# A change to a kernel

A Trainium2 kernel in Tile. Each change is traced through the code before it is run; then its result is given, and at the end why.

## The inputs

From the reference program:

~~~python
D_MODEL = 1024
BATCH = 1
SEQ = 1024
DEPTH = 1
N_META = 16
CHUNK = 64
META_PAD = (-N_META) % CHUNK
DN_HEADS = 8
DN_DK = 128
DN_DV = 128
DN_QK = DN_HEADS * DN_DK
DN_VW = DN_HEADS * DN_DV
DN_CONV = 5
SC_WIDTH = 1024
SC_CONV = 3
D_FF = -(-8 * D_MODEL // (3 * 256)) * 256
RMS_EPS = 1e-6
L2_EPS = 1e-6
SPLIT_SIZES = [DN_QK, DN_QK, DN_VW, DN_VW, 2 * DN_HEADS, 2 * DN_HEADS,
               SC_WIDTH, SC_WIDTH, SC_WIDTH, D_MODEL, D_MODEL]
W_IN_COLS = sum(SPLIT_SIZES)
SPLIT_POINTS = list(np.cumsum(SPLIT_SIZES)[:-1].tolist())
kernel_name = "hybrid_deltanet_shortconv_encoder"
_drawn_inputs = setup_inputs
def setup_inputs(seed: int = 0) -> dict:
    key = jax.random.key(seed)
    ks = jax.random.split(key, 20)
    f32 = jnp.float32
    def nrm(k, shape, scale):
        return jax.random.normal(k, shape, f32) * scale
    x = jax.random.normal(ks[0], (BATCH, SEQ, D_MODEL), f32)
    meta_tokens = nrm(ks[1], (N_META, D_MODEL), 1.0)
    norm1_w = 1.0 + nrm(ks[2], (DEPTH, D_MODEL), 0.02)
    w_in = nrm(ks[3], (DEPTH, D_MODEL, W_IN_COLS), D_MODEL ** -0.5)
    dn_conv_w = nrm(ks[4], (DEPTH, DN_CONV, DN_QK * 2 + DN_VW), DN_CONV ** -0.5)
    A_log = jnp.log(jax.random.uniform(ks[5], (DEPTH, 2, DN_HEADS), f32, 1.0, 16.0))
    dt = jnp.exp(jax.random.uniform(ks[6], (DEPTH, 2, DN_HEADS), f32, np.log(1e-3), np.log(1e-1)))
    dt_bias = dt + jnp.log(-jnp.expm1(-dt))
    dn_norm_w = 1.0 + nrm(ks[7], (DEPTH, DN_DV), 0.02)
    sc_conv_w = nrm(ks[8], (DEPTH, SC_CONV, SC_WIDTH), SC_CONV ** -0.5)
    w_branch_dn = nrm(ks[9], (DEPTH, DN_VW, D_MODEL), DN_VW ** -0.5)
    w_branch_sc = nrm(ks[10], (DEPTH, SC_WIDTH, D_MODEL), SC_WIDTH ** -0.5)
    w_out = nrm(ks[11], (DEPTH, D_MODEL, D_MODEL), D_MODEL ** -0.5)
    norm2_w = 1.0 + nrm(ks[12], (DEPTH, D_MODEL), 0.02)
    w_gate_up = nrm(ks[13], (DEPTH, D_MODEL, 2 * D_FF), D_MODEL ** -0.5)
    w_down = nrm(ks[14], (DEPTH, D_FF, D_MODEL), D_FF ** -0.5)
    final_norm_w = 1.0 + nrm(ks[15], (D_MODEL,), 0.02)
    return {"x": x, "meta_tokens": meta_tokens, "norm1_w": norm1_w, "w_in": w_in,
            "dn_conv_w": dn_conv_w, "A_log": A_log, "dt_bias": dt_bias, "dn_norm_w": dn_norm_w,
            "sc_conv_w": sc_conv_w, "w_branch_dn": w_branch_dn, "w_branch_sc": w_branch_sc,
            "w_out": w_out, "norm2_w": norm2_w, "w_gate_up": w_gate_up, "w_down": w_down,
            "final_norm_w": final_norm_w}
def setup_inputs(seed=0):
    import zlib
    import numpy as np
    out = dict(_drawn_inputs(seed))
    spreads = {}
    factors = {'meta_tokens': 3.73,
     'norm1_w': 2.724,
     'dn_norm_w': 29.639,
     'norm2_w': 13.373,
     'final_norm_w': 8.189}
    for name, (base, spread) in spreads.items():
        noise = np.random.default_rng([zlib.crc32(name.encode()), seed]).standard_normal(out[name].shape)
        drawn = base * np.exp(spread * noise) if base else spread * noise
        out[name] = __import__('jax').numpy.asarray(drawn.astype(out[name].dtype))
    for name, factor in factors.items():
        out[name] = (out[name] * factor).astype(out[name].dtype)
    return out
~~~

## The kernel

This version passes the check below. Parts that the changes do not touch are left out, as marked.

~~~python
from contextlib import ExitStack
import concourse.bass as bass
import concourse.tile as tile
from concourse import mybir
from concourse.masks import make_identity
from concourse._compat import with_exitstack
F32 = mybir.dt.float32
F32R = mybir.dt.float32r
I32 = mybir.dt.int32
AF = mybir.ActivationFunctionType
ALU = mybir.AluOpType
PSUM = bass.MemoryType.PSUM
DRAM = bass.MemoryType.DRAM
P = 128
D = 1024
KT = 8
SEQ = 1024
META = 16
L = SEQ + META
C0 = 48
LP = C0 + L
H = 8
NC = 8
# ... lines 24 to 30 left out
def encoder_layer(ctx: ExitStack, tc: tile.TileContext, x, meta, norm1_w, w_in,
# ... lines 32 to 37 left out
    keep = ctx.enter_context(tc.tile_pool(name="keep", bufs=1))
    keep.tile([P, 24], F32, name="pad")
    wp = ctx.enter_context(tc.tile_pool(name="wp", bufs=2))
    ap_ = ctx.enter_context(tc.tile_pool(name="ap", bufs=1))
    ps = ctx.enter_context(tc.tile_pool(name="ps", bufs=3, space=PSUM))
    dr = ctx.enter_context(tc.tile_pool(name="dr", bufs=1, space=DRAM))
    cnt = {"n": 0}
    def uid(s):
        cnt["n"] += 1
        return f"{s}_{cnt['n']}"
    def s4(n=1024):
        return tp.tile([P, 1024], F32, tag="s4", name=uid("s4"), bufs=4)[:, :n]
    def psm():
        return ps.tile([P, 512], F32, tag="m", name=uid("pm"), bufs=3)
# ... lines 52 to 62 stand in the diff
    def transpose(dst, src, n=P):
        nc.tensor.transpose(dst, src, ident[:n, :n])
# ... lines 65 to 68 left out
    def rawtile(shape):
        raw_slots.append(raw_slots.pop(0))
        pool, tag = raw_slots[-1]
        return pool.tile(shape, F32, tag=tag, name=uid("raw"), bufs=1)
    def wtiles(shape):
        return [wp.tile(shape, F32R, tag=g, name=uid(g), bufs=2) for g in ("wh", "wl")]
# ... lines 75 to 109 left out
    def norm_T(t, rs, hn):
# ... lines 111 to 115 left out
        for g in range(2):
            pt = psany().rearrange("p (k t) -> p k t", k=4)
# ... lines 118 to 129 left out
        b22, t1, t2, t3 = (m[:, :, c] for m in m32)
# ... lines 131 to 135 left out
    def turn_T2(c):
        b21h, b21l = (m[:, :, c].bitcast(F32) for m in mov["B21"])
        t2 = m32[2][:, :, c]
# ... lines 139 to 144 left out
    z_d = [dr.tile([P, SEQ], F32, name=f"z_d{i}") for i in range(H)]
    o_d = [dr.tile([P, SEQ], F32, name=f"o_d{i}") for i in range(KT)]
    xn_d = [dr.tile([P, D], F32, name=f"xn_d{i}") for i in range(KT)]
    cols = keep.tile([P, 25], F32, name="cols")
# ... lines 149 to 157 left out
    d1 = ph1.enter_context(tc.tile_pool(name="d1", bufs=1))
# ... lines 159 to 161 left out
    HOP, TOPE, DEP = 200, 370, 127
# ... lines 163 to 165 left out
    T = {"pe": 0.0, "dve": 0.0, "act": 0.0, "pool": 0.0}
    def on(e, ns, ready=0.0):
        T[e] = max(T[e], ready, T["pe"]) + ns
# ... lines 169 to 172 left out
    def V(n, kind=0):
        return on("dve", (68 + 1.042 * n, 130 + 1.042 * n, 130 + 0.52 * n)[kind])
    def A(n):
        return on("act", 144 + 0.834 * n)
    class Job:
        def __init__(self, gen):
            self.gen, self.ready, self.done, self.spent = gen, T["pe"], False, 0.0
        def step(self):
            t0 = T["dve"]
            r = next(self.gen, "end")
            if r == "end":
                self.done = True
# ... lines 185 to 187 left out
    lanes = {"conv": [], "short": [], "fs": [], "norm": []}
    spent = {"conv": 0.0, "short": 0.0, "fs": 0.0, "norm": 0.0}
    def enqueue(lane, gen):
# ... lines 191 to 193 left out
        lanes[lane].append(j)
        return j
    def force(job):
        for q in lanes.values():
            if job in q:
                while not job.done:
# ... lines 200 to 206 stand in the diff
        a, b = (d1.tile([P, 2, L], F32, tag="kq", name=uid("tt"), bufs=3).rearrange("p a t -> p (a t)")[:, :2048]
                .rearrange("p (k t) -> p k t", k=4) for _ in range(2))
# ... lines 209 to 215 left out
        for name, t, terms in (
# ... lines 217 to 220 left out
            for k in (slice(0, 2), slice(2, 4)):
                x0 = terms[0]
                x0 = x0[0](x0[1], k, x0[2]) if isinstance(x0, tuple) else x0[:, k]
                for op, *y in terms[1:]:
                    y = y[0](y[1], k, y[2]) if len(y) == 3 else y[0][:, k]
                    nc.vector.tensor_tensor(out=t[:, k], in0=x0, in1=y, op=op)
                    V(1024)
# ... lines 228 to 230 left out
    def pump():
        while T["dve"] <= T["pe"] + 700:
# ... lines 233 to 245 left out
            if len(cand) > 1 and "short" in cand:
                cand.remove("short")
            k = min(cand, key=lambda q: spent[q])
            T["dve"] = max(now, lanes[k][0].ready)
            spent[k] += lanes[k][0].step() * WEIGHT[k]
            if lanes[k][0].done:
# ... lines 252 to 266 left out
    def row_buffer():
        if len(raws) >= 3:
# ... lines 269 to 275 stand in the diff
            while st_["rows"] < h0 + hn + 4:
                yield max(T["pe"], T["dve"]) + 300
            for t in (0, 1, 3, 4):
                nc.vector.scalar_tensor_tensor(out=acc, in0=raw[:, h0 + t:h0 + t + hn], scalar=wc[:, t, col:col + 1],
                                               in1=acc, op0=ALU.mult, op1=ALU.add)
                V(hn, 1)
                yield T["dve"] + DEP
            nc.scalar.activation(acc, acc, AF.Silu)
            on("act", 0, T["dve"] + HOP)
            t = A(hn)
        yield t
    def u_qkv(h, i, w):
        st_ = heads[h]
# ... lines 289 to 291 left out
        for ci, (t0, n) in enumerate(QUERY if i == 1 else QCH):
            po = psm()
            yield from dense_steps(po, w, hx, t0, n, sweep=(h == i == ci == 0))
            if raw is None:
                if i == 0:
                    while freed < h - 2:
                        T["pe"] += 100
                        yield
                    st_["kq"] = d1.tile([P, 2, L], F32, tag="kq", name=uid("kq"), bufs=3)
                    st_["vT"] = d1.tile([P, L], F32, tag="vT", name=uid("vT"), bufs=2)
                dst = (st_["kq"][:, 0], st_["kq"][:, 1], st_["vT"])[i]
# ... lines 303 to 307 left out
            nc.scalar.activation(dst[:, t0:t0 + n], po[:, :n], AF.Copy, scale=wc[:, 2, col:col + 1])
# ... lines 309 to 311 left out
            if ci == 1:
                job = enqueue("conv", conv_job(raw, dst, col, sub, META if i == 1 else 0))
                raws.append(job)
        key = ("tk", "tq", "tv")[i]
        def watch():
            return job.done
# ... lines 318 to 324 stand in the diff
            for t in range(1, 3):
                nc.vector.scalar_tensor_tensor(out=yc[:, :512], in0=cx[:, 1 + t + 512 * i:1 + t + 512 * i + 512],
                                               scalar=cols[:, 8 * t + j:8 * t + j + 1], in1=yc[:, :512],
                                               op0=ALU.mult, op1=ALU.add)
                V(512, 1)
                yield T["dve"] + DEP
            nc.sync.dma_start(yc_d[j][:, 512 * i:512 * i + 512], yc[:, :512])
    def u_short(j, i, w):
        st_ = shorts[j]
        if i < 2:
            for t0, n in ((14, 322), (336, 320), (656, 384)):
                po = psm()
                yield from dense_steps(po, w, hx, t0, n)
                if "cx" not in st_:
                    st_["cx"] = row_buffer()
                    nc.gpsimd.memset(st_["cx"][:, 1026:1028], 0.0)
                    raws.append(Job(iter(())))
# ... lines 342 to 345 left out
                else:
                    nc.vector.tensor_tensor(out=sl, in0=po[:, :n], in1=sl, op=ALU.mult)
                    V(n)
            if i == 1:
                st_["yc"] = []
                st_["job"] = enqueue("short", short_job(st_["cx"], j, st_["yc"]))
                raws[st_["ri"]] = st_["job"]
# ... lines 353 to 360 stand in the diff
                po = psm()
                yield from dense_steps(po, w, hx, META + 512 * i2, 512)
                yc = ycs[i2]
                nc.vector.tensor_tensor(out=yc, in0=po, in1=yc, op=ALU.mult)
                V(512)
                nc.sync.dma_start(p_d[j][:, 512 * i2:512 * i2 + 512], yc)
    def u_z(h, w):
        for i in range(2):
            po = psm()
            yield from dense_steps(po, w, hx, META + 512 * i, 512)
            th = half_buffer()[:, :512]
            nc.scalar.activation(th, po, AF.Silu)
            A(512)
            nc.sync.dma_start(z_d[h][:, 512 * i:512 * i + 512], th)
# ... lines 375 to 377 left out
    def fs_job(h, fN, fP):
        for j in range(31):
            n = 31 - j
            r = j // 2 + 1
            tm = dn.tile([P, 136], F32, tag="tm", name=uid("tm"), bufs=1)
            tv = tm[:, :r * n].rearrange("p (r i) -> p r i", r=r)
# ... lines 384 to 397 left out
    lock = {"scan": None}
    def take(who):
        while lock["scan"] is not None:
            yield T["pe"] + 100
        lock["scan"] = who
    def g_decay(h, st_):
        st_["exp"] = {}
        PQ = st_["PQ"] = PQs[h % 2]
# ... lines 406 to 409 left out
        def masked(i):
            nc.vector.tensor_tensor(out=PQ[:, i], in0=PQ[:, i], in1=mask2, op=ALU.add)
            V(256)
        arrived = []
        for i0, i1 in ((0, 6), (6, 8)) if h > 1 else ((0, 8),):
            for i in range(i0, i1):
                while h > 1 and heads[h - 2]["steps"] <= i:
                    yield T["pe"] + 100
                arrived.append(fetch(i))
# ... lines 419 to 423 left out
            yield T["dve"] + HOP
            on("act", LOAD)
            for i in range(i0, i1):
                for d, c in enumerate((i, NC - 1 - i)):
                    hd = d * 8 + h
                    nc.scalar.activation(PQ[:, i, d], PQ[:, i, d], AF.Exp, bias=negG2[:, c, hd:hd + 1])
                    st_["exp"][c, d] = on("act", 295)
            on("act", LOAD)
            yield T["act"]
# ... lines 433 to 442 stand in the diff
        def square(src, dst, p=P):
            jk = dn.tile([P, P], F32, tag="jk", name=uid("jk"))
            nc.scalar.activation(jk[:p], src, AF.Square, accum_out=dst)
            return on("act", 400)
        def tok(c2):
            pt = psd().rearrange("p (c a d) -> p c a d", c=2, a=2)
            for c in range(2):
                for a, s in ((0, kT), (1, qT)):
                    transpose(pt[:, c, a], s[:, cs(2 * c2 + c)])
            return pt, pe(4 * 107)
        pt = psd()
        transpose(pt[:, :P], kT[:, 0:P])
        mm(pt[:, P:P + META], kT[:, 0:P], kT[:, 0:META], start=True, stop=True)
# ... lines 456 to 458 left out
        nc.scalar.copy(kn[:, 8], pt[:, :P])
        A(P)
        square(pt[:META, :P], ssk[:META, 8:9], META)
        Nm = dn.tile([META, META], F32, tag="Nm", name=uid("Nm"), bufs=2)
        st_["Nm"] = Nm
        nc.vector.tensor_tensor(out=Nm, in0=pt[:META, P:P + META], in1=Dm[:, h], op=ALU.mult)
        V(META, 1)
        yield max(T["act"], T["dve"])
        for c2 in range(4):
            pt, t = nxt
# ... lines 469 to 494 left out
        NP = st_["NP"] = NPs[h % 2]
        PQ = st_["PQ"]
# ... lines 497 to 501 left out
        for n, c in enumerate(order):
# ... lines 503 to 515 left out
            both = PQf[:, a:b + 1:b - a]
# ... lines 517 to 536 left out
    def g_inv(h, st_):
        NP = st_["NP"]
# ... lines 539 to 554 left out
        yield V(256) - TOPE + DEP
        nc.vector.transpose(fN.rearrange("p i (s x) -> p i s x", s=2),
                            E.rearrange("p d c i -> p i (d c)").unsqueeze(2).broadcast_to([P, 32, 2, 2 * NC]))
        yield V(1024) - TOPE + DEP
        job = enqueue("fs", fs_job(h, fN, fP))
        while not job.done:
            yield T["pe"] + 100
        XT = dn.tile([P, 2, 512], F32, tag="fN", name=uid("XT"))
        Z = XT[:, 0].rearrange("p (d c i) -> p d c i", d=2, c=NC)
        X64 = XT[:, 1].rearrange("p (c i) -> p c i", c=NC)
# ... lines 565 to 567 left out
        yield V(512) - TOPE + DEP
        W = dn.tile([P, 16, 32], F32, tag="fP", name=uid("W")).rearrange("p (d c) i -> p d c i", d=2)
        nc.vector.transpose(W, Z)
        yield V(512) + HOP - TOPE
        yield from take("inv")
        pairs = ((0, 0, 1), (0, 2, 3), (1, 1, 0), (1, 3, 2))
        T2 = dn.tile([P, NC, 32], F32, tag="T2", name=uid("T2"))
        rows_, turned_ = (W, Z), (Z, W)
# ... lines 576 to 582 stand in the diff
        t = pe(1150)
        for d, b in ((0, 2), (0, 3), (1, 0), (1, 1)):
            diag(d, b)
# ... lines 586 to 593 stand in the diff
                if a in (0, 3):
                    mm(px[B(b), c], rows_[d][B(b), d, c], T2[B(b), c], start=True, stop=True)
# ... lines 596 to 600 left out
        nc.vector.tensor_copy(X64[B(1), :, 0:32], px[B(1)])
        nc.vector.tensor_copy(X64[B(2), :, 32:64], px[B(2)])
        t = on("dve", 920)
# ... lines 604 to 615 stand in the diff
        yield pe(1000)
        nc.scalar.mul(T3, pt, -1.0)
        t = A(512)
# ... lines 619 to 625 stand in the diff
        yield pe(1000)
        nc.scalar.copy(NP[lo, :, 0, hi], pp[lo])
        A(512)
# ... lines 629 to 660 stand in the diff
        yield pe(215)
        w = dn.tile([P, P], F32, tag="w0", name=uid("w"))
        nc.vector.tensor_scalar(out=w, in0=bank[:, 0], scalar1=ce[:, 8, 0:1], scalar2=None, op0=ALU.mult)
        yield V(P, 1)
        mm(bank[:, 1], kn[:, 8], w, start=True, stop=True)
        yield pe(215)
        S0 = dn.tile([P, P], F32, tag="S0", name=uid("S"), bufs=2)
        nc.vector.tensor_copy(S0, bank[:, 1])
        yield V(P, 1)
        S = [S0, None]
        seen = set()
        for i in range(NC):
            cd = (i, NC - 1 - i)
            hd = (h, 8 + h)
            act_ = [d for d in range(2) if S[d] is not None]
            near += i == NEAR
            b1, b2 = newbank(), newbank()
            for d in act_:
                mm(b1[:, d], kT[:, cs(cd[d])], S[d], start=True, stop=True)
            t = pe(215 * len(act_))
            for d in act_:
                mm(b2[:, d], qT[:, cs(cd[d])], S[d], start=True, stop=True)
            pe(215 * len(act_))
            yield t
            r0 = [vS[:, cd[0]], vS[:, cd[1]]]
            for d in act_:
                c = cd[d]
                r0[d] = dn.tile([P, P], F32, tag=f"r{d}", name=uid("r0"))
                nc.vector.scalar_tensor_tensor(out=r0[d], in0=b1[:, d], scalar=negEG[:, c, hd[d]:hd[d] + 1], in1=vS[:, c],
# ... lines 690 to 698 stand in the diff
            w = [None, None]
            v2 = [None, None]
            for d in range(2):
                c = cd[d]
                w[d] = dn.tile([P, P], F32, tag=f"w{d}", name=uid("w"))
                nc.scalar.activation(w[d], b1[:, 2 + d], AF.Copy, scale=ce[:, c, d:d + 1])
                t = A(P)
            for d in range(2):
                c = cd[d]
                v2[d] = dn.tile([P, P], F32, tag=f"v2{d}", name=uid("v2"))
                nc.scalar.activation(v2[d], b1[:, 2 + d], AF.Copy, scale=cc[:, c, d:d + 1])
                A(P)
            yield t
            if i < NC - 1:
                for d in range(2):
                    mm(b1[:, d], kn[:, cd[d]], w[d], start=True, stop=True)
                t = pe(430)
            for d in range(2):
                mm(b2[:, 2 + d], PQ[:, i, d], v2[d], start=True, stop=True)
            t2 = pe(430)
            st_["steps"] = i + 1
            if i < NC - 1:
# ... lines 721 to 730 left out
            else:
                freed += 1
                yield t2
            for d in range(2):
# ... lines 735 to 738 left out
                if d not in act_:
                    nc.scalar.copy(oacc[c], b2[:, 2 + d])
                    A(P)
                    continue
                if first:
                    nc.scalar.activation(oacc[c], b2[:, d], AF.Copy, scale=eg)
                    A(P)
                else:
                    nc.vector.scalar_tensor_tensor(out=oacc[c], in0=b2[:, d], scalar=eg, in1=oacc[c],
                                                   op0=ALU.mult, op1=ALU.add)
                    V(P, 1)
                nc.vector.tensor_tensor(out=oacc[c], in0=b2[:, 2 + d], in1=oacc[c], op=ALU.add)
                V(P)
                if not first:
                    jk = dn.tile([P, P], F32, tag="jk", name=uid("jk"))
# ... lines 754 to 759 stand in the diff
            V(9)
# ... lines 761 to 767 stand in the diff
            yield T["pe"] + 300
# ... lines 769 to 787 stand in the diff
                 for h in range(H) for i, off in enumerate((OK, OQ, OV))]
    fill_units = [(OZ + h * P, lambda w, h=h: u_z(h, w), None, None) for h in range(H)]
    fill_units += [(off + j * P, lambda w, j=j, i=i: u_short(j, i, w), None, i)
                   for j in range(8) for i, off in enumerate((OSC, OSX))]
# ... lines 792 to 798 stand in the diff
    def pick():
        mid = fill_units and fill_units[0][3] == 1
        if qkv_units and qkv_ok() and not (mid and qkv_units[0][3] == 2):
            u = qkv_units.pop(0)
        elif fill_units:
# ... lines 804 to 809 left out
    def split_part(u, i):
        u[3][0] = i + 1
        k = slice(4 * (i // 2), 4 * (i // 2) + 4)
        if i % 2:
            nc.vector.tensor_tensor(out=u[1][1][:, k], in0=u[2][:, k], in1=u[1][0][:, k].bitcast(F32), op=ALU.subtract)
            V(512)
        else:
# ... lines 817 to 823 stand in the diff
            ndec += 1
        h = nnorm
        if h < H and ndec and h < scaled_heads + 3 and not norms and all(k in heads[h] and heads[h][k]() for k in ("tk", "tq")):
            norms.append([g_norm(h, heads[h]), T["dve"] + HOP, h])
            nnorm += 1
        h = nmeta
        if h < H and not metas and heads[h].get("Nm_done"):
            metas.append([g_meta(h, heads[h]), T["dve"] + HOP, h])
            nmeta += 1
        h = ninv
# ... lines 834 to 864 stand in the diff
        warm = st.tile([P, 1], F32, name="warm")
        nc.gpsimd.memset(warm, 0.0)
        nc.scalar.activation(warm, warm, AF.Square)
        baT = d1.tile([P, L], F32, tag="vT", name="baT", bufs=2)[:64]
        wba = st.tile([P, KT, 64], F32R, name="wba")
        raw_ba = st.tile([P, KT, 32], F32, name="wba_raw")
        rows = st.tile([P, 2, P], F32, name="rows")
        wc = c1.tile([P, 5, 24], F32, name="wc")
# ... lines 873 to 879 stand in the diff
            if t == 0:
                nc.sync.dma_start(xs[0][:META], meta)
# ... lines 882 to 884 left out
        def root(t):
            p = size(t)
            nc.scalar.activation(jk[:p], xs[t][:p], AF.Square, scale=RD, accum_out=rss[t][:p, 0:1])
# ... lines 888 to 891 left out
                nc.vector.scalar_tensor_tensor(out=xs[t][:p, c], in0=xs[t][:p, c], scalar=rss[t][:p, 1:2], in1=w1row[:p, c],
                                               op0=ALU.mult, op1=ALU.mult)
# ... lines 894 to 900 stand in the diff
        def part(t, g):
            p = size(t)
            cols_ = slice(C0 + P * t, C0 + P * t + p)
            return banks[t, g], high_tiles[g][:, :, cols_], cols_, p
        def highs(t):
            for g in range(2):
                bank, h_, _, p = part(t, g)
                nc.scalar.copy(h_, bank[:, :, :p])
        def lows(t, g):
            bank, h_, cols_, p = part(t, g)
            for i2, l_ in enumerate(low_tiles[g:1 + 2 * g]):
                k2 = slice(2 * i2, 2 * i2 + l_.shape[1])
                nc.vector.tensor_tensor(out=l_[:, :, cols_], in0=bank[:, k2, :p], in1=h_[:, k2].bitcast(F32), op=ALU.subtract)
        def small_gates(ci):
            t0, n = QCH[ci]
            po = psd()
# ... lines 917 to 922 left out
        def steps(g, n=KT):
# ... lines 924 to 969 left out
        pt = psd()
# ... lines 971 to 1021 left out
        steps(gen0)
        for _ in gen0:
# ... lines 1024 to 1028 left out
        steps(gen1)
        for _ in gen1:
            pass
        small_gates(2)
    beta, negG2, negEG, ed, eGl, eG = (c1.tile([P, 9, 16], F32, name=n) for n in ("beta", "negG2", "negEG", "ed", "eGl", "eG"))
    Dm = c1.tile([META, 8, META], F32, name="Dm")
# ... lines 1035 to 1041 stand in the diff
        nc.sync.dma_start(dtb, dt_bias.rearrange("a b c -> a (b c)").broadcast_to([P, 16]))
        nc.sync.dma_start(alg, A_log.rearrange("a b c -> a (b c)").broadcast_to([P, 16]))
        nc.gpsimd.memset(BA, 0.0)
        gcs = [scratch[:, 1008 + 72 * d:1080 + 72 * d].rearrange("p (h c) -> p h c", h=8) for d in range(2)]
        for gc in gcs:
            nc.gpsimd.memset(gc, 0.0)
        pba = psd()
        pbm = psd()
# ... lines 1050 to 1054 left out
        pv = pba.rearrange("p (c a n) -> p c a n", c=8, a=2)
        nc.scalar.copy(BA[:, 0:8], pv[:, :, 0])
        nc.scalar.copy(BA[:META, 8], pbm[:META, 0:32])
        A(512)
        yield T["act"] + HOP
        nc.vector.tensor_tensor(out=BA[:, 0:8], in0=pv[:, :, 1], in1=BA[:, 0:8], op=ALU.add)
# ... lines 1061 to 1095 left out
        for d in range(2):
            pt = psd().rearrange("p (a n) -> p a n", a=4)
# ... lines 1098 to 1109 left out
            pr = psd()
# ... lines 1111 to 1116 left out
        yield T["act"] + HOP
# ... lines 1118 to 1123 left out
        for h in range(H):
            nc.scalar.activation(Dm[:, h], Dm[:, h], AF.Exp, bias=negG2[:META, 8, h:h + 1])
            A(16)
# ... lines 1127 to 1132 stand in the diff
    def tri(m, diag, up):
        nc.gpsimd.memset(m, 1.0)
# ... lines 1135 to 1148 left out
    meta_inv = [dn.tile([P, P], F32, name=f"meta_inv{i}") for i in range(2)]
# ... lines 1150 to 1152 left out
    decs.append([g_gates(), T["pe"], None])
# ... lines 1154 to 1166 left out
        for n_, _ in enumerate(u[0][1](u[1])):
# ... lines 1168 to 1172 left out
        for _ in g:
            pass
    ph1.close()
    tp = ctx.enter_context(tc.tile_pool(name="tp", bufs=1))
    def big(tag, shape, dtype=F32R):
        return tp.tile(shape, dtype, tag=tag, name=uid(tag))
    mg = [None, None]
    lo, hi = slice(0, 512), slice(512, 1024)
    halves = (lo, hi)
# ... lines 1182 to 1192 left out
    def halved(pr, k, n):
# ... lines 1194 to 1196 left out
        h_, l_ = (pool.tile([P, D], F32R, tag=g, name=uid(g), bufs=2 if g[0] == "w" else 1) for g in tags)
# ... lines 1198 to 1202 left out
    def seven(pairs, X, Y, tok, evict, between, moving={}, snap=snap, last_first=False):
        p1s = u2s = p5s = None
        ready = []
        for n, (key, bank, first) in enumerate((("A", X, True), ("B", Y, True), ("C", X, False), ("D", Y, True),
# ... lines 1207 to 1209 left out
            for k in range(4):
                h_, l_ = ready.pop(0) if ready else halved(pairs[key], k, 512 if key in moving else D)
# ... lines 1212 to 1247 left out
    def g_block(d, key, r, c):
        block(L_(d, key), w_gate["b" if d is gb else "a"], r, c)
# ... lines 1250 to 1258 left out
    yc = s4(SEQ)
    nc.sync.dma_start(yc, yc_d[7])
    for i in range(2):
        po = psany()
        dense(po, w, hx, C0 + META + 512 * i, 512)
        nc.vector.tensor_tensor(out=yc[:, halves[i]], in0=po, in1=yc[:, halves[i]], op=ALU.mult)
        front.pop(0)()
    nc.sync.dma_start(p_d[7], yc)
    for f in front:
# ... lines 1268 to 1274 stand in the diff
    def pieces(n=4):
        return [t[:, halves[i]] for t in (s4() for _ in range(n // 2)) for i in range(2)]
    def evict_gate(dst):
        def evict(r, half, bank, plus):
            for t in range(4):
                if plus is None:
# ... lines 1281 to 1283 left out
                    nc.scalar.activation(x_, bank[t], AF.Tanh, scale=0.5)
                else:
                    x_ = plus[t]
                    add(x_, bank[t], x_)
# ... lines 1288 to 1293 stand in the diff
        [[], [lambda: by_two(sub, L_(gb, "F"), L_(gb, "B"), L_(gb, "C"))], [], [], []],
        [[lambda: (new(ga, "E", "b2"), g_block(ga, "E", 1, 0), t_block(ga, "E", "T3"))], [], [], [], []],
# ... lines 1296 to 1301 left out
    during_ga = [
# ... lines 1303 to 1309 left out
         [lambda: by_two(sub, R_(sc, "E"), R_(sc, "C"), R_(sc, "E"))],
         [lambda: by_two(sub, L_(sc, "C"), L_(sc, "C"), L_(sc, "E"))], []],
# ... lines 1312 to 1317 stand in the diff
    def sc_late():
        PF, PG = sc["F"], sc["G"] = pair("ah0"), pair("ah1")
        p_block(PF[:, :, hi], 1, 1)
        block(PG[:, :, lo], w_bsc, 1, 1)
    def gate_half(src, j, half, ths):
        if j % 2 == 0:
            ths.append(s4())
        th = ths[-1][:, halves[j % 2]]
        nc.sync.dma_start(th, src[j][:, halves[half]])
        return th
    def evict_sc(r, half, bank, plus):
        ths = []
        for t in range(4):
            th = gate_half(tb_d, 4 * r + t, half, ths)
            if mg[r] is None:
                mg[r] = big(("mA", "mB")[r], [P, 4, SEQ], F32)
            x_ = bank[t]
            if plus is not None:
                x_ = plus[t]
                add(x_, bank[t], x_)
            nc.vector.scalar_tensor_tensor(out=mg[r][:, t, halves[half]], in0=th, scalar=1.0, in1=x_,
# ... lines 1339 to 1393 left out
    seven(dn_, bank_d, bank_m, (1, 0), evict_dn, during_dn, last_first=True)
# ... lines 1395 to 1483 left out
        for o_, a, b in ((b11, b12, b11), (b12, b22, b12), (b22, b22, b11), (b21, b21, b22)):
# ... lines 1485 to 1500 left out
    def operands(a, b, k):
        nonlocal step, rings, early
        if step < 2:
            h_, l_ = wtiles([P, D])
        elif step < 4:
            if early is None:
                early = big("mB", [P, 4, D])
            h_, l_ = (early[:, 2 * (step - 2) + i] for i in range(2))
        else:
            if rings is None:
                rings = eighths([ap_.tile([P, 4, D], F32R, tag=f"ah{i}", name=f"ring_h{i}") for i in range(2)]), eighths(low([D]))
            h_, l_ = (r[step % 8] for r in rings)
# ... lines 1513 to 1532 left out
    third = stationary1(2)
# ... lines 1534 to 1537 left out
    p1_2 = [tp.tile([P, 512], F32, tag="t2", name=uid("t2"), bufs=2) for _ in range(2)]
# ... lines 1539 to 1562 left out
            a11, a21 = (tp.tile([P, 512], F32, tag="t2", name=uid("t2"), bufs=2) for _ in range(2))
# ... lines 1564 to 1592 left out
    wfr = big("w2", [P, D], F32)
    nc.sync.dma_start(wfr, final_w.unsqueeze(0).broadcast_to([P, D]))
    rows2 = big("mA", [P, 4, D], F32)
    rows = [s4(D) for _ in range(4)] + [rows2[:, t] for t in range(4)]
    for t in range(KT):
# ... lines 1598 to 1604 stand in the diff
        mm(bank[t], h_[:, c], h_[:, hi], start=first, stop=False)
        mm(bank[t], h_[:, c], l_[:, hi], start=False, stop=False)
        mm(bank[t], l_[:, c], h_[:, hi], start=False, stop=last)
    def accumulate(t, part, po):
        add(rows[t][:, part], po, rows[t][:, part])
    def finish(t, put_off=False):
        ss = keep.tile([P, 4], F32, tag="ss3", name=uid("ss3"), bufs=2)
        r = rows[t]
        o_ = out[t * P:t * P + P]
        if t < 4:
            nc.scalar.activation(junk[:, 0:D], r, AF.Square, scale=RD, accum_out=ss[:, 0:1])
            rsqrt(ss[:, 2:3], ss[:, 0:1], EPS)
            nc.vector.scalar_tensor_tensor(out=r, in0=r, scalar=ss[:, 2:3], in1=wfr, op0=ALU.mult, op1=ALU.mult)
            nc.sync.dma_start(o_, r)
            return
        nc.scalar.activation(junk[:, D:D + 512], r[:, lo], AF.Square, scale=RD, accum_out=ss[:, 1:2])
        rsqrt(ss[:, 2:3], ss[:, 1:2], half_ss[t])
        w_ = hiw[:, (t - 4) * 512:(t - 3) * 512]
        def rest():
            nc.scalar.activation(w_, w_, AF.Copy, scale=ss[:, 2:3])
            nc.sync.dma_start(o_[:, hi], w_)
# ... lines 1626 to 1631 left out
    def half_step(hl, i, first, last):
        h_, l_ = hl
# ... lines 1634 to 1638 left out
    def finish_last(kept, put_off):
        r, o_ = rows[7], out[7 * P:8 * P]
# ... lines 1641 to 1654 left out
    for n, (a, b, bank) in enumerate((("A11", "B11", bank_x), ("A12", "B21", bank_y), ("S2", "T2", bank_x), ("S1", "T1", bank_y),
                                      ("S3", "T3", bank_x), ("S4", "B22", bank_y), ("A22", "T4", bank_x))):
# ... lines 1657 to 1693 left out
def kernel(**inputs):
# ... lines 1695 to 1700 left out
    for name in _INS:
        a = _np.ascontiguousarray(inputs[name])
        arrays[f"in_{name}_dram"] = a
        args.append(nc.dram_tensor(f"in_{name}_dram", a.shape, mybir.dt.from_np(a.dtype), kind="ExternalInput").ap())
    args.append(nc.dram_tensor("out_0_dram", (1, SEQ, D), F32, kind="ExternalOutput").ap())
# ... lines 1706 to 1709 left out
~~~

## The check

Each version is built for the chip and then run in the instruction-level simulator with its race detector on. The run must end, and the outputs must be finite and agree with the reference within bounds. A version can fail by a data race, a semaphore race, a deadlock, NaN or inf, wrong values, a read of memory that it has not written, or a refusal by the build. The simulator fills memory that was never written with NaN and refuses most reads of bytes that still belong to an earlier tile. Tile gives a tile its slot at its first write; tiles of one tag take their slots in the order in which the code first writes them, while other ready work may be reordered; a deadlock over slots is found when the kernel is built.

## Change 1, to the kernel above

~~~diff
--- before.py
+++ after.py
@@ -52,11 +52,13 @@
     def psd():
         return ps.tile([P, 512], F32, tag="e", name=uid("pe"), bufs=2)
     def pss():
-        return ps.tile([P, 512], F32, tag="d", name=uid("pd"), bufs=3)
+        return ps.tile([P, 512], F32, tag="d", name=uid("pd"), bufs=2)
+    def psv():
+        return ps.tile([P, 512], F32, tag="v", name=uid("pv"), bufs=1)
     rot = {"i": 0}
     def psany():
         rot["i"] += 1
-        return (psm, psm, psm, psd, psd, pss, pss, pss)[rot["i"] % 8]()
+        return (psm, psm, psm, psd, psd, pss, pss, psv)[rot["i"] % 8]()
     ident = keep.tile([P, P], F32, name="ident")
     make_identity(nc, ident)
     mm = nc.tensor.matmul
@@ -200,7 +202,7 @@
                     while not q[0].done:
                         q[0].step()
                     q.pop(0)
-    WEIGHT = {"conv": 1.0, "short": 1.0, "fs": 0.33, "norm": 0.1}
+    WEIGHT = {"conv": 1.0, "short": 1.0, "fs": 4.0, "norm": 0.1}
     rest = []
     t_h = {n: dr.tile([P, 4, 512], F32, name=f"sum_{n}") for n in ("T1", "T2", "T3", "T4")}
     def block_sums():
@@ -269,7 +271,9 @@
             force(raws[-3])
         return d1.tile([P, 1044], F32, tag="ra", name=uid("ra"), bufs=3)
     def half_buffer():
-        return d1.tile([P, 520], F32, tag="rb", name=uid("rb"), bufs=3)
+        return d1.tile([P, 512], F32, tag="rb", name=uid("rb"), bufs=1)
+    def conv_buffer():
+        return d1.tile([P, 512], F32, tag="yb", name=uid("yb"), bufs=1)
     def conv_job(raw, dst, col, st_, first):
         for h0, hn in ((first, 520 - first), HALF[1]):
             acc = dst[:, h0:h0 + hn]
@@ -318,7 +322,7 @@
         st_[key] = watch
     def short_job(cx, j, ycs):
         for i in range(2):
-            yc = half_buffer()
+            yc = conv_buffer()
             ycs.append(yc)
             nc.scalar.activation(yc[:, :512], cx[:, 1 + 512 * i:513 + 512 * i], AF.Copy, scale=cols[:, j:j + 1])
             yield A(512)
@@ -353,8 +357,8 @@
             else:
                 st_["ri"] = len(raws) - 1
         else:
-            force(st_["job"])
-            ycs = [half_buffer()[:, :512] for _ in range(2)]
+            force(shorts[-1]["job"])
+            ycs = [half_buffer(), conv_buffer()]
             for i2 in range(2):
                 nc.sync.dma_start(ycs[i2], yc_d[j][:, 512 * i2:512 * i2 + 512])
             for i2 in range(2):
@@ -433,10 +437,10 @@
     def g_norm(h, st_):
         kq = st_["kq"]
         kT, qT = kq[:, 0], kq[:, 1]
-        small = dn.tile([P, 9, 12], F32, tag="small", name=uid("small"), bufs=3)
+        small = dn.tile([P, 9, 11], F32, tag="small", name=uid("small"), bufs=3)
         st_["small"] = small
-        ssk, ssq, rk2, ssk1, y, _, sk = (small[:, :, i] for i in range(7))
-        cc, ce = small[:, :, 7:9], small[:, :, 9:11]
+        ssk, ssq, rk2, ssk1, y, sk = (small[:, :, i] for i in range(6))
+        cc, ce = small[:, :, 6:8], small[:, :, 8:10]
         nc.gpsimd.memset(small, 1.0)
         kn = dn.tile([P, 9, P], F32, tag="kn", name=uid("kn"), bufs=3)
         st_["kn"] = kn
@@ -576,7 +580,7 @@
         def diag(d, b):
             nc.scalar.copy(NP[B(b), :, d, B(b)], rows_[d][B(b), d])
             on("act", 415)
-        pt = pss()[:, :256].rearrange("p (c i) -> p c i", c=NC)
+        pt = psv()[:, :256].rearrange("p (c i) -> p c i", c=NC)
         for c in range(NC):
             for d, a, b in pairs:
                 mm(pt[B(b), c], NP[B(a), c, d, B(b)], turned_[d][B(a), d, c], start=True, stop=True)
@@ -586,8 +590,8 @@
         yield t
         nc.scalar.mul(T2, pt, -1.0)
         yield A(256)
-        pp = pss()[:, :256].rearrange("p (c i) -> p c i", c=NC)
-        px = pss()[:, :256].rearrange("p (c i) -> p c i", c=NC)
+        both = psv().rearrange("p (a c i) -> p a c i", a=2, c=NC)
+        pp, px = both[:, 0], both[:, 1]
         for c in range(NC):
             for d, a, b in pairs:
                 mm(pp[B(a), c], T2[B(b), c], rows_[d][B(b), d, c], start=True, stop=True)
@@ -604,12 +608,13 @@
         for d, a, b in pairs:
             nc.scalar.copy(NP[B(a), :, d, B(b)], pp[B(a)])
             on("act", 375)
+        t = max(t, T["act"] + HOP)
         for b in (2, 3):
             diag(1, b)
-        yield max(t, T["act"] + HOP - 1400)
+        yield t
         lo, hi = slice(0, 64), slice(64, 128)
         T3 = XT[:, 0].rearrange("p (c i) -> p c i", c=NC)
-        pt = pss().rearrange("p (c i) -> p c i", c=NC)
+        pt = psv().rearrange("p (c i) -> p c i", c=NC)
         for c in range(NC):
             mm(pt[hi, c], NP[lo, c, 0, hi], X64[lo, c], start=True, stop=True)
             mm(pt[lo, c], NP[hi, c, 1, lo], X64[hi, c], start=True, stop=True)
@@ -619,7 +624,7 @@
         for b in (0, 1):
             diag(0, b)
         yield t
-        pp = pss().rearrange("p (c i) -> p c i", c=NC)
+        pp = psv().rearrange("p (c i) -> p c i", c=NC)
         for c in range(NC):
             mm(pp[lo, c], T3[hi, c], NP[hi, c, 0, hi], start=True, stop=True)
             mm(pp[hi, c], T3[lo, c], NP[lo, c, 1, lo], start=True, stop=True)
@@ -629,32 +634,34 @@
         nc.scalar.copy(NP[hi, :, 1, lo], pp[hi])
         yield A(512) + HOP
         lock["scan"] = None
-    def g_scan(h, st_):
-        nonlocal freed, near, scaled_heads
-        kq, vT, small, kn, NP, PQ = (st_[k] for k in ("kq", "vT", "small", "kn", "NP", "PQ"))
-        kT, qT = kq[:, 0], kq[:, 1]
-        ssk, ssq, rk2, ssk1, y, _, sk = (small[:, :, i] for i in range(7))
-        cc, ce = small[:, :, 7:9], small[:, :, 9:11]
-        sso = small[:, :, 11]
-        vS = dn.tile([P, 9, P], F32, tag="vS", name=uid("vS"))
-        yield from take("scan")
-        def newbank():
-            return pss().rearrange("p (a n) -> p a n", a=4)
-        for grp in ((8, 0, 7), (1, 2, 3), (4, 5, 6)):
-            pt = newbank()
+    def vbank():
+        return psv().rearrange("p (a n) -> p a n", a=4)
+    def g_vals(h, st_):
+        vT, sk = st_["vT"], st_["small"][:, :, 5]
+        for grp, free in (((8, 3, 4), 5), ((2, 5, 1), 7), ((6, 0, 7), 8)):
+            while h and heads[h - 1].get("steps", 0) < free:
+                yield T["pe"] + 100
+            yield from take("vals")
+            pt = vbank()
             for i, c in enumerate(grp):
                 transpose(pt[:, i], vT[:, 0:P] if c == 8 else vT[:, cs(c)])
             yield pe(330)
             for i, c in enumerate(grp):
                 nc.scalar.activation(vS[:, c], pt[:, i], AF.Copy, scale=sk[:, c:c + 1])
                 A(P)
-        lock["scan"] = None
-        yield T["act"] + HOP - 1000
-        while not (st_.get("inverted") and st_.get("learned")):
-            yield T["pe"] + 100
-        yield from take("scan")
+            lock["scan"] = None
+            yield T["act"] + HOP
+    def g_scan(h, st_):
+        nonlocal freed, near
+        kq, small, kn, NP, PQ = (st_[k] for k in ("kq", "small", "kn", "NP", "PQ"))
+        kT, qT = kq[:, 0], kq[:, 1]
+        cc, ce = small[:, :, 6:8], small[:, :, 8:10]
+        sso = small[:, :, 10]
+        st_["steps"] = 0
+        def newbank():
+            return pss().rearrange("p (a n) -> p a n", a=4)
         Pm = st_["Pm"]
-        O = dn.tile([P, NC, P], F32, tag="o", name=uid("o"))
+        O = st_["O"] = dn.tile([P, NC, P], F32, tag="o", name=uid("o"), bufs=2)
         oacc = [O[:, c] for c in range(NC)]
         bank = newbank()
         mm(bank[:, 0], Pm, vS[:, 8], start=True, stop=True)
@@ -690,9 +697,6 @@
                                                op0=ALU.mult, op1=ALU.add)
                 t = V(P, 1)
             yield t
-            if i == NC - 1:
-                zT = vS[:, 0:NC]
-                nc.sync.dma_start(zT, z_d[h].rearrange("p (c t) -> p c t", c=NC))
             for d in range(2):
                 mm(b1[:, 2 + d], NP[:, cd[d], d], r0[d], start=True, stop=True)
             yield pe(430)
@@ -754,6 +758,11 @@
                     nc.scalar.activation(jk, oacc[c], AF.Square, accum_out=sso[:, c:c + 1])
                     on("act", 310)
             yield t
+    def g_out(h, st_):
+        nonlocal scaled_heads
+        small, O = st_["small"], st_["O"]
+        ssq, y, sso = (small[:, :, i] for i in (1, 4, 10))
+        oacc = [O[:, c] for c in range(NC)]
         def norm():
             nc.vector.tensor_scalar(out=ssq, in0=ssq, scalar1=EPS, scalar2=EPS * P, op0=ALU.add, op1=ALU.mult)
             nc.vector.scalar_tensor_tensor(out=sso, in0=sso, scalar=1.0 / P, in1=ssq, op0=ALU.mult, op1=ALU.add)
@@ -761,7 +770,6 @@
             V(9)
             rsqrt(y, sso)
             yield T["dve"] + DEP
-        lock["scan"] = None
         yield T["act"] + HOP
         job = enqueue("norm", norm())
         while not job.done:
@@ -769,19 +777,21 @@
         yield T["dve"] + 2300
         for c4 in range(2):
             oT = O[:, 4 * c4:4 * c4 + 4]
-            pt = newbank()
             for c in range(4):
                 nc.scalar.activation(oacc[4 * c4 + c], oacc[4 * c4 + c], AF.Copy, scale=y[:, 4 * c4 + c:4 * c4 + c + 1])
                 t = A(P)
             scaled_heads += c4
             yield t
+            yield from take("out")
+            pt = vbank()
             for c in range(4):
                 transpose(pt[:, c], oacc[4 * c4 + c])
             yield pe(430)
-            nc.vector.scalar_tensor_tensor(out=oT, in0=pt, scalar=cols[:, 24:25], in1=zT[:, 4 * c4:4 * c4 + 4],
-                                           op0=ALU.mult, op1=ALU.mult)
-            V(512, 1)
+            nc.scalar.activation(oT, pt, AF.Copy, scale=cols[:, 24:25])
+            t = A(512)
+            lock["scan"] = None
             nc.sync.dma_start(o_d[h][:, c4 * 512:(c4 + 1) * 512].rearrange("p (c t) -> p c t", c=4), oT)
+            yield t
     heads = [dict() for _ in range(H)]
     shorts = [dict() for _ in range(8)]
     qkv_units = [(off + h * P, lambda w, h=h, i=i: u_qkv(h, i, w), h, i)
@@ -792,7 +802,7 @@
     fill_units += [(OSB + j * P, lambda w, j=j: u_short(j, 2, w), None, None) for j in range(7)]
     NEAR = 1
     done = freed = near = scaled_heads = 0
-    decs, norms, metas, invs, scans = [], [], [], [], []
+    decs, norms, metas, invs, vals, scans, outs = [], [], [], [], [], [], []
     def qkv_ok():
         h, i = qkv_units[0][2:]
         return h < near + 3 and (i < 2 or h < nscan + 2)
@@ -817,7 +827,7 @@
             nc.scalar.copy(u[1][0][:, k], u[2][:, k])
             A(512)
     def start_streams():
-        nonlocal ndec, nnorm, nmeta, ninv, nscan
+        nonlocal ndec, nnorm, nmeta, ninv, nvals, nscan, nout
         h = ndec
         if h < H and h < freed + 3 and not decs and (h < 2 or "steps" in heads[h - 2]):
             decs.append([g_decay(h, heads[h]), T["dve"] + HOP, h])
@@ -834,31 +844,39 @@
         if h < H and not invs and heads[h].get("normed"):
             invs.append([g_inv(h, heads[h]), T["dve"] + HOP, h])
             ninv += 1
+        h = nvals
+        if h < H and not vals and heads[h].get("sk") and "tv" in heads[h] and heads[h]["tv"]():
+            vals.append([g_vals(h, heads[h]), T["dve"] + HOP, h])
+            nvals += 1
         h = nscan
-        if h < H and not scans and heads[h].get("sk") and "tv" in heads[h] and heads[h]["tv"]():
-            scans.append([g_scan(h, heads[h]), T["dve"] + HOP, h])
+        if h < H and not scans and all(heads[h].get(k) for k in ("inverted", "learned", "valued")):
+            scans.append([g_scan(h, heads[h]), T["pe"], h])
             nscan += 1
             if nscan == H:
                 rest.append(block_sums())
+        h = nout
+        if h < H and not outs and heads[h].get("scanned"):
+            outs.append([g_out(h, heads[h]), T["pe"], h])
+            nout += 1
     def run_streams():
         nonlocal done
         again = True
         while again:
             again = False
-            for q in (scans, invs, metas, norms, decs):
+            for q in (scans, vals, invs, metas, outs, norms, decs):
                 if q and q[0][1] <= T["pe"]:
                     again = True
                     r = next(q[0][0], None)
                     if r is None:
                         h = q.pop(0)[2]
-                        if q is scans:
-                            done += 1
-                        elif q is not decs:
-                            heads[h]["inverted" if q is invs else "learned" if q is metas else "normed"] = True
+                        done += q is outs
+                        for q_, what in ((scans, "scanned"), (vals, "valued"), (invs, "inverted"), (metas, "learned"), (norms, "normed")):
+                            if q is q_:
+                                heads[h][what] = True
                     else:
                         q[0][1] = r
             start_streams()
-    ndec = nnorm = nmeta = ninv = nscan = 0
+    ndec = nnorm = nmeta = ninv = nvals = nscan = nout = 0
     ph1.enter_context(tc.manual_schedule())
     with tc.tile_pool(name="st", bufs=1) as st:
         w1row = st.tile([P, D], F32, name="w1row")
@@ -873,7 +891,7 @@
         xs = [st.tile([P, D], F32, name=f"xr{t}") for t in range(9)]
         jk = st.tile([P, D], F32, name="jk_first")
         rss = [st.tile([P, 2], F32, name=f"rs{t}") for t in range(9)]
-        banks = {}
+        banks, turns = {}, {"i": 0}
         def size(t):
             return P if t < 8 else META
         def load(t):
@@ -894,7 +912,9 @@
         def turned(t):
             p = size(t)
             for g in range(2):
-                bank = banks[t, g] = (psd() if g and t < 2 else pss()).rearrange("p (k t) -> p k t", k=4)
+                third = psd if g and t < 2 else (pss, pss, psv)[turns["i"] % 3]
+                turns["i"] += third is not psd
+                bank = banks[t, g] = third().rearrange("p (k t) -> p k t", k=4)
                 for k in range(4):
                     kk = 4 * g + k
                     transpose(bank[:, k, :p], xs[t][:p, kk * P:(kk + 1) * P], p)
@@ -1035,7 +1055,7 @@
     grow = dr.tile([8, 9, 2, P], F32, name="grow")
     def g_gates():
         small_v = lambda: on("dve", 240)
-        scratch = dn.tile([P, 9, P], F32, tag="vS", name=uid("scratch")).rearrange("p a b -> p (a b)")
+        scratch = vS.rearrange("p a b -> p (a b)")
         BA = scratch[:, 0:288].rearrange("p (c n) -> p c n", c=9)
         a_, e_, z_, z2, sr = (scratch[:, 288 + 144 * i:432 + 144 * i].rearrange("p (c n) -> p c n", c=9) for i in range(5))
         dtb, alg = (c1.tile([P, 16], F32, name=n) for n in ("dtb", "alg"))
@@ -1127,6 +1147,7 @@
             if h % 2:
                 yield T["act"]
     dn = ph1.enter_context(tc.tile_pool(name="dn", bufs=1))
+    vS = dn.tile([P, 9, P], F32, name="vS")
     NPs, PQs = ([dn.tile([P, NC, 2, P], F32, name=f"{n}{i}") for i in range(2)] for n in ("NP", "PQ"))
     tris = NPs[0].rearrange("p c d i -> p (c d) i")
     mask2 = c1.tile([P, 2, P], F32, name="mask2")
@@ -1268,7 +1289,7 @@
         f()
     raw_slots.extend((tp, f"raw{i}") for i in range(2))
     bank_m = [psm(), psm(), psm(), psd()]
-    bank_d = [psd(), pss(), pss(), pss()]
+    bank_d = [psd(), pss(), pss(), psv()]
     def states(r, half):
         c = slice(C0 + META + 512 * half, C0 + META + 512 * half + 512)
         return lambda k: tuple(x[4 * r + k][:, c] for x in hx)
@@ -1288,6 +1309,14 @@
                     nc.scalar.activation(x_, x_, AF.Tanh, scale=0.5)
                 nc.sync.dma_start(dst[4 * r + t][:, halves[half]], x_)
         return evict
+    def times_z(j):
+        o_ = big("w2", [P, D], F32)
+        nc.sync.dma_start(o_, o_d[j])
+        for h_ in halves:
+            z_ = tp.tile([P, 512], F32, tag="t2", name=uid("t2"), bufs=2)
+            nc.sync.dma_start(z_, z_d[j][:, h_])
+            nc.vector.tensor_tensor(out=o_[:, h_], in0=o_[:, h_], in1=z_, op=ALU.mult)
+        nc.sync.dma_start(o_d[j], o_)
     during_gb = [
         [[], [], [], [], []],
         [[lambda: (new(ga, "A", "b0"), g_block(ga, "A", 0, 0))], [], [], [], []],
@@ -1312,6 +1341,8 @@
         [[lambda: (new(sc, "B", "b1"), block(L_(sc, "B"), w_bsc, 0, 1), p_block(R_(sc, "B"), 1, 0))],
          [lambda: by_two(add, R_(sc, "C"), R_(sc, "E"), R_(sc, "A"))],
          [lambda: by_two(add, L_(sc, "D"), L_(sc, "C"), L_(sc, "A"))], [], []]]
+    for j in range(H):
+        during_gb[1 + j // 2][2 + 2 * (j % 2)].append(lambda j=j: times_z(j))
     for d, X, Y, dst, during in ((gb, bank_m, bank_d, tb_d, during_gb), (ga, bank_d, bank_m, ta_d, during_ga)):
         seven(d, X, Y, (0, 1), evict_gate(dst), during, {"A": states(0, 0), "B": states(1, 0), "F": states(1, 1)},
               lambda n: pieces())
@@ -1598,7 +1629,7 @@
         nc.sync.dma_start(rows[t], xn_d[t])
     hiw, junk = (t.rearrange("p k c -> p (k c)") for t in (big("b1", [P, 4, 512], F32), big("b2", [P, 4, 512], F32)))
     us = big("b3", [P, 4, 512], F32)
-    bank_x, bank_y = [psm(), psm(), psm(), psd()], [psd(), pss(), pss(), pss()]
+    bank_x, bank_y = [psm(), psm(), psm(), psd()], [psd(), pss(), pss(), psv()]
     def tile_step(bank, hl, t, first, last):
         h_, l_ = hl
         c = slice(t * P, t * P + P)
~~~

### Trace

**1. Hunks in order.**
- PSUM: tag "d" 3→2 slots; new tag "v" (`psv`, 1 slot); `psany` ends in `psv`.
- `WEIGHT["fs"]` 0.33→4.0: trace order of DVE jobs.
- `half_buffer`: tag "rb", 512 columns, 1 slot; new `conv_buffer`, tag "yb", 1 slot.
- `short_job` uses `conv_buffer`.
- `u_short` i=2: forces `shorts[-1]["job"]`; `ycs` is one "rb" and one "yb" tile.
- `g_norm`: `small` 12→11 columns, indices shifted.
- `g_inv`: the `pt`, `pp` and `px` tiles from `psv`; `pp`, `px` share one tile.
- `g_scan` split into `g_vals`, `g_scan`, `g_out`; `vS` persistent; "o" gets 2 slots; scan lock dropped from `g_scan`.
- `zT` removed; `g_out` scales on ACT only.
- Stream bookkeeping for `vals`, `outs`.
- `turned` rotates `pss, pss, psv`.
- `g_gates` scratch is `vS`.
- `bank_d`, `bank_y` end in `psv`; `times_z` added into `during_gb`.

**2. PSUM budget.** m 3 + e 2 + d 2 + v 1 = 8 banks, as before. `psany`, `turned`, `bank_d`, `bank_y` keep a three-bank rotation from d, d, v. In `g_scan`, `bank`, then `b1, b2` per step need two live "d" slots: `bank` is read by `tensor_copy(S0, bank[:, 1])` before step 0's `b2` is written, and each step's `b1`, `b2` are fully read in traced order before the next pair. `g_out` no longer draws from "d". Closed.

**3. Tag "v".** Users in phase 1: `g_inv` after `take("inv")`, `g_vals` after `take("vals")`, `g_out` after `take("out")`. Each traces the readers of its tile before `lock["scan"] = None`. Inside `g_inv`: `pt` is read by `mul(T2, pt)` before `both`; `pp`, `px` are copied before the next `pt`; `mul(T3, pt)` precedes the last `pp`. One slot suffices.

**4. `pp` and `px` in one bank: a row-tile collision?** The Trainium skill, "PSUM — Partial Sum Buffer", states that two TensorE writes from different row tiles of one tiling mode into one bank × quadrant collide. With pairs (d,a,b) = (0,0,1), (0,2,3), (1,1,0), (1,3,2):
- `mm(pp[B(a), c], T2[B(b), c], ...)`: quadrant a from row tile b: q0←r1, q2←r3, q1←r0, q3←r2.
- `mm(px[B(b), c], rows_[d][B(b), d, c], T2[B(b), c])`: quadrant b from row tile b.
- The printed guard is `if a in (0, 3)`, b = 1 and 2: q1←r1, q2←r2. These match the readers `px[B(1)]`, `px[B(2)]`.
- Quadrant 1 is then written from r0 (`pp`) and r1 (`px`); quadrant 2 from r3 (`pp`) and r2 (`px`).
For c=0 the issue order is pp q0 r1, px q1 r1, pp q2 r3, pp q1 r0, pp q3 r2, px q2 r2. `px` q1 from r1 and `pp` q1 from r0 stand two instructions apart, in the same bank, on disjoint columns (0:256 against 256:512), with no data dependency and no wait between them. Matmuls start in program order, but different row tiles run concurrently. The same repeats for c=1..7. In the passing version the two were separate live `pss()` tiles, so separate banks, and each quadrant of each bank had one row tile. The change merges them: a PSUM bank conflict on every schedule, first in `g_inv` of head 0. `start=True` on all of them means the written-bits cause no wrong sum.

**5. Readers of the shared bank.** DVE copies `px[B(1)]`, `px[B(2)]`; ACT copies `pp[B(a)]`. Both are one tile, and Tile serializes different engines on one bank of a tensor. Closed there; only PE against PE stays open.

**6. `small` indices.** Columns 0–5 ssk, ssq, rk2, ssk1, y, sk; cc 6:8; ce 8:10; sso 10. `g_vals` takes column 5 (sk), `g_out` 1, 4, 10 (ssq, y, sso). All consistent and inside 11; `memset(small, 1.0)` covers them.

**7. `vS` overwrite order.** Step i of head h−1 reads `vS[:, i]` and `vS[:, 7-i]`; `steps = i+1` is set after the `mm(b1[:, 2 + d], NP, r0[d])` of that step. Last reads: chunk 8 before the loop; 3, 4 at i=4 (steps 5); 2, 5 at i=5 and 1, 6 at i=6 (steps 7); 0, 7 at i=7 (steps 8). Groups (8,3,4) free 5, (2,5,1) free 7, (6,0,7) free 8 all hold. `vS[:, c]` at i=0, d=1 is read directly by the matmul, also before steps 1. For h=0, `vS` holds gate scratch: `g_vals(0)` needs `sk`, from `g_norm`, which needs `ndec` ≥ 1, and `g_decay` starts only with `not decs`, after `g_gates` ends. Closed.

**8. `vT` slots.** Tag "vT" has 2 slots; `h < nscan + 2` means scan h−2 began, which now requires "valued", so its `vT` readers are traced. Closed.

**9. "o" and `small` slots.** `g_out(h)` can lag: scan h+2 needs norm h+2, gated only by `h < scaled_heads + 3`, so O of head h+2 may be first written before `g_out(h)` is traced. That needs `g_out(h)` to lag a whole scan; it starts at "scanned" and takes a few µs. Possible in principle, unlikely. `small` (3 slots) is guarded by `scaled_heads`, raised after the last read of `y`.

**10. Single-slot buffers.** `u_z` writes `th` and traces its DMA before the next "rb" tile. `short_job` traces the DMA of `yc` before the next "yb" tile, and one lane runs its jobs in order. `force(shorts[-1]["job"])`: OSB units come after all OSC/OSX units, so the job exists, and forcing it drains earlier jobs; `yc_d[j]` is written. Each `ycs` tile is loaded, multiplied and stored.

**11. SBUF.** "rb" shrinks from 6240 to 2048 bytes, "yb" adds 2048, "o" adds 4096, `small` drops about 100: net near +1.9 KiB per partition. The total cannot be formed; some of the tiles are left out.

**12. `times_z`.** j=0..7 lands at `during_gb[1..4][2 or 4]`; rows 1–3 are printed with five entries, the later rows left out. It runs in `seven(gb)`, before `seven(dn_)`; the reads of `o_d` are left out. Load, two multiplies on SBUF, store on the DRAM tile `o_d[j]` are tracked. Any other users of "w2" and "t2" in that span would stand in left-out lines. The product `pt * cols[:, 24] * z` equals the old one; `z_d[h]` layout matches `o_d[h]`, and `u_z` finishes in phase 1.

**13. Weighing.** Step 4 is certain on every schedule: two row tiles write quadrants 1 and 2 of the one "v" bank unsynchronised. It is met in head 0's inversion, provided the build fits. Space (step 11) and slot deadlock (step 9) are only possible and have no printed line forcing them. The forecast is a PSUM bank conflict reported as a data race.

Verdict before the run: it fails with a data race (chance of passing: 30 in 100).

### Result

The version failed with a data race.

~~~text
PsumBankConflict: PSUM bank conflict (core 0): PE WRITE(pv_279_2347) and the earlier PE WRITE(pv_279_2347) both use PSUM bank 7, partitions 32-63, and nothing orders them: the earlier instruction is PE instruction #1103 and engine PE is only synchronized with PE instructions through #1080. PSUM collision: two Tensor Engine matmuls from different row tiles (stationary operands at SBUF partitions 32 and 0, tiling mode 32x32) write the same PSUM bank quadrant (partitions 32-63 and 32-63) without ordering. The PE array runs different row tiles of one tiling mode concurrently; on trn2 this is NRT error 1004 (PSUM_COLLISION) at 4 or more fp32 columns per matmul and silently wrong sums at 1-2 columns.
Prior Instruction I-2349 :  PE Matmult out=[dt.float32@pv_279_2347_set+16640:[[512, 32], [1, 32]]] in=[dt.float32@T2_265_2257_set+8192:[[256, 32], [1, 32]], dt.float32@W_262_2241_set+16384:[[512, 32], [1, 32]]] start_tensor_calc=True stop_tensor_calc=True tile_size=(32, 32) tile_position=(32, 32) 
Current Instruction I-2351 :  PE Matmult out=[dt.float32@pv_279_2347_set+16384:[[512, 32], [1, 32]]] in=[dt.float32@XT_259_2223_set+256:[[1024, 32], [1, 32]], dt.float32@T2_265_2257_set:[[256, 32], [1, 32]]] start_tensor_calc=True stop_tensor_calc=True tile_size=(32, 32) tile_position=(0, 32) 
~~~

## Trying a fix

Step 4 found this: `pv_279_2347` is `both`, I-2349 is `px` in quadrant 1 from row tile 32, and I-2351 is `pp` there from row tile 0. The repair must give `px` another bank; `psm` leaves the scan's two "d" slots untouched.

~~~diff
--- before.py
+++ after.py
@@ -591,6 +591,6 @@
         nc.scalar.mul(T2, pt, -1.0)
         yield A(256)
-        both = psv().rearrange("p (a c i) -> p a c i", a=2, c=NC)
-        pp, px = both[:, 0], both[:, 1]
+        pp = psv()[:, :256].rearrange("p (c i) -> p c i", c=NC)
+        px = psm()[:, :256].rearrange("p (c i) -> p c i", c=NC)
         for c in range(NC):
             for d, a, b in pairs:
~~~

Each quadrant of either live bank now gets one row tile. Tag "m" has three slots: the printed projection units evict one `po` before opening the next, so `px` leaves two for them, and total banks stay eight. The new risk is a left-out holder of more "m" tiles while streams run. SBUF space, the "o" slots of step 9 and the "w2" and "t2" uses in `times_z` remain possible hidden faults, but none is forced by printed lines. Chance of passing: 72 in 100.

The patched version passed the check.

The pass confirms that separate banks for `pp` and `px` remove the conflict and that no second fault lay behind it in the build or simulator; the patched version was not run on a chip. The patch is a cure, with no added wait in the code. The try's "must give `px` another bank" is too strict: an explicit order between the two row tiles' writes would also satisfy the rule. It gives up one part of the change: `px` no longer stays within "v", and takes one of the three "m" slots that the projections use. No other printed place needs mending.

## Why change 1 failed

The rule is the row-tile one of the Trainium skill, "PSUM — Partial Sum Buffer": TensorE writes from different row tiles of one tiling mode into one bank × quadrant collide unless software orders them, disjoint columns or not. The same matmul lines were safe before because `pp` and `px` were two live `pss()` tiles, so two banks. A chip would be harmed: each matmul writes 32 columns, and the page gives error 1004 from 4 columns up.

The trace in hindsight. Step 4 decided it and named the reported pair. Head 0 is likely; the message names no head.

Step 9's "gated only by `h < scaled_heads + 3`" is false: the line also requires `ndec`, `not norms` and the "tk", "tq" watches. Step 11's "+1.9 KiB" recounts to −4192 + 2048 + 4096 − 108 = 1844 bytes before padding, 1.8 KiB. Step 3's list of the phase 1 users of tag "v" omits `turned`, which draws from `psv` before `ph1.close()`; step 2 does count it.

Step 2 (reads of `b1`) and step 12 rested on left-out lines. The patched version keeps the two-slot "o" tag, the added space and `times_z`, so the doubts of steps 9, 11 and 12 are settled for the build and simulator.

To carry over. When a change packs two matmul outputs into one PSUM tile, list for each 32-partition quadrant the start partition of every writer's operands. Writes from two row tiles of one tiling mode in one bank × quadrant conflict unless something orders them, even on disjoint columns; separate banks or an explicit order cure it.
